# A change to a kernel

A Trainium2 kernel in raw Bass. Each change is traced through the code before it is run; then its result is given, and at the end why.

## The inputs

From the reference program:

~~~python
D_MODEL = 1024
BATCH = 1
SEQ = 256
DEPTH = 2
N_A_LAYERS = DEPTH // 2
RET_HEADS = D_MODEL // 256
RET_DK = 256
RET_DV = 512
RET_CHUNK = 128
ATT_HEADS = D_MODEL // 128
ATT_HD = 128
MOBA_BLOCK = 256
MOBA_TOPK = 3
MOBA_QCHUNK = 16
D_FF = 2816
N_EXPERTS = 8
MOE_TOP_K = 2
D_FF_EXPERT = 3584
ALPHA = (2 * DEPTH) ** 0.25
BETA = (8 * DEPTH) ** -0.25
LN_EPS = 1e-5
GN_EPS = 1e-6
NEG_INF = -1e30
kernel_name = 'hybrid_retnet_moba_yoco_moe'
_drawn_inputs = setup_inputs
def setup_inputs(seed: int = 0) -> dict:
    key = jax.random.key(seed)
    ks = jax.random.split(key, 16)
    D = D_MODEL
    n_a = N_A_LAYERS
    n_b = DEPTH - n_a
    n_dense = (DEPTH + 1) // 2
    n_moe = DEPTH // 2
    qk_w = RET_HEADS * RET_DK
    v_w = RET_HEADS * RET_DV
    def nrm(k, shape, scale):
        return jax.random.normal(k, shape, jnp.float32) * scale
    x = nrm(ks[0], (BATCH, SEQ, D), 1.0)
    ln_g = 1.0 + nrm(ks[1], (DEPTH, 2, D), 0.02)
    ln_b = nrm(ks[2], (DEPTH, 2, D), 0.02)
    col_scale = jnp.concatenate([jnp.ones((2 * qk_w,), jnp.float32),
                                 jnp.full((v_w,), BETA, jnp.float32),
                                 jnp.ones((v_w,), jnp.float32)])
    ret_w_in = nrm(ks[3], (n_a, D, 2 * qk_w + 2 * v_w), D ** -0.5) * col_scale
    ret_gn_g = 1.0 + nrm(ks[4], (n_a, v_w), 0.02)
    ret_gn_b = nrm(ks[5], (n_a, v_w), 0.02)
    ret_w_out = nrm(ks[6], (n_a, v_w, D), BETA * v_w ** -0.5)
    kv_scale = jnp.concatenate([jnp.ones((D,), jnp.float32), jnp.full((D,), BETA, jnp.float32)])
    kv_w = nrm(ks[7], (D, 2 * ATT_HEADS * ATT_HD), D ** -0.5) * kv_scale
    moba_w_q = nrm(ks[8], (n_b, D, ATT_HEADS * ATT_HD), D ** -0.5)
    moba_w_out = nrm(ks[9], (n_b, ATT_HEADS * ATT_HD, D), BETA * D ** -0.5)
    ffn_w_in = nrm(ks[10], (n_dense, D, 2 * D_FF), D ** -0.5)
    ffn_w_out = nrm(ks[11], (n_dense, D_FF, D), BETA * D_FF ** -0.5)
    moe_router = nrm(ks[12], (n_moe, D, N_EXPERTS), D ** -0.5)
    moe_w_in = nrm(ks[13], (n_moe, N_EXPERTS, D, 2 * D_FF_EXPERT), D ** -0.5)
    moe_w_out = nrm(ks[14], (n_moe, N_EXPERTS, D_FF_EXPERT, D), BETA * D_FF_EXPERT ** -0.5)
    return {'x': x, 'ln_g': ln_g, 'ln_b': ln_b,
            'ret_w_in': ret_w_in, 'ret_gn_g': ret_gn_g, 'ret_gn_b': ret_gn_b, 'ret_w_out': ret_w_out,
            'kv_w': kv_w, 'moba_w_q': moba_w_q, 'moba_w_out': moba_w_out,
            'ffn_w_in': ffn_w_in, 'ffn_w_out': ffn_w_out,
            'moe_router': moe_router, 'moe_w_in': moe_w_in, 'moe_w_out': moe_w_out}
def setup_inputs(seed=0):
    import zlib
    import numpy as np
    out = dict(_drawn_inputs(seed))
    spreads = {}
    factors = {'ret_gn_g': 7.605, 'ret_gn_b': 8.0}
    for name, (base, spread) in spreads.items():
        noise = np.random.default_rng([zlib.crc32(name.encode()), seed]).standard_normal(out[name].shape)
        drawn = base * np.exp(spread * noise) if base else spread * noise
        out[name] = __import__('jax').numpy.asarray(drawn.astype(out[name].dtype))
    for name, factor in factors.items():
        out[name] = (out[name] * factor).astype(out[name].dtype)
    return out
~~~

## The kernel

This version passes the check below. Parts that the changes do not touch are left out, as marked.

~~~python
import math
from contextlib import ExitStack
import concourse.bass as bass
import concourse.mybir as mybir
ALU = mybir.AluOpType
ACT = mybir.ActivationFunctionType
AX = mybir.AxisListType
F32 = mybir.dt.float32
F32R = mybir.dt.float32r
U32 = mybir.dt.uint32
I32 = mybir.dt.int32
P = 128
BANK = 512
RAW = 6
SPLIT = 3
# ... lines 16 to 23 left out
def build(nc, x, ln_g, ln_b, ret_w_in, ret_gn_g, ret_gn_b, ret_w_out, kv_w, moba_w_q, moba_w_out,
          ffn_w_in, ffn_w_out, moe_router, moe_w_in, moe_w_out, out):
    _, SEQ, D = x.shape
    T = SEQ // P
    KD = D // P
    DEPTH = ln_g.shape[0]
    ALPHA = (2 * DEPTH) ** 0.25
    RH = D // 256
    VW = ret_w_out.shape[1]
    DV = VW // RH
    RIN = ret_w_in.shape[2]
    AH = D // P
    FF = ffn_w_out.shape[1]
    FB = 256
    NFB = FF // FB
# ... lines 39 to 42 left out
    U_RET_IN = 0
    U_RET_OUT = U_RET_IN + RIN // BANK * 2
    U_FFN = U_RET_OUT + VW // P // 2
    U_KVQ = U_FFN + 3 * NFB
# ... lines 47 to 74 left out
        pair, b, j = phase // (2 * (LAST + 1)), phase // 2 % (LAST + 1), 2 * (phase // (2 * (LAST + 1))) + phase % 2
# ... lines 76 to 103 left out
    Y_AT = {END[j, "out", LAST]: j for j in range(JOBS - 1)}
    SCATTER_AT = {END[j, "out", LAST] + (4 + 4 * t if j < JOBS - 2 else 3 + 3 * t): (j, t) for j in range(JOBS - 1) for t in range(T)}
# ... lines 106 to 113 stand in the diff
    kv_in = kv_w.rearrange("(k p) n -> p k n", p=P)
    q_in = moba_w_q.rearrange("a (k p) n -> p (a k) n", p=P)
# ... lines 116 to 119 left out
    moe_out = moe_w_out.rearrange("a e (k p) n -> p (a e k) n", p=P)
    router_in = moe_router.rearrange("a (k p) n -> p (a k) n", p=P)
# ... lines 122 to 127 stand in the diff
    ctx = ExitStack()
    with ctx:
        def sem(name):
            return ctx.enter_context(nc.semaphore(name))
        map_at = [(nc.sbuf_base + 31) // 32 * 32]
        def place(name, shape, dt=F32, at=None):
            size = (math.prod(shape[1:]) * 4 + 31) // 32 * 32
            line = ALIGN if size >= ALIGN else 32
            start = (map_at[0] + line - 1) // line * line if at is None else at
            assert start + size <= nc.sbuf_usable_end, name
            if at is None:
                map_at[0] = start + size
            return nc.alloc_sbuf_tensor_at(name, shape, dt, offset=start), start
        raw, _ = place("raw", [P, RAW, UNIT])
        whi, _ = place("whi", [P, SPLIT, UNIT], F32R)
        wlo, _ = place("wlo", [P, SPLIT, UNIT], F32R)
        h, _ = place("h", [P, T, D])
# ... lines 145 to 150 stand in the diff
        neg_mean, _ = place("neg_mean", [P, T])
        square_sum, _ = place("square_sum", [P, T])
        std, _ = place("std", [P, T])
        spare, _ = place("spare", [P, 1])
        rstd, _ = place("rstd", [P, T])
        router, _ = place("router", [P, KD, EX])
        iota_expert, _ = place("iota_expert", [P, EX])
        area = map_at[0]
        qkT, _ = place("qkT", [P, 2 * KD, SEQ])
        zT_hi, zT_at = place("zT_hi", [P, VW // P, SEQ], F32R)
        vals, vals_at = place("vals", [P, RH, T, DV])
        zT_lo, _ = place("zT_lo", [P, VW // P, SEQ], F32R, at=vals_at)
        gated, _ = place("gated", [P, RH, T, DV])
        decay, _ = place("decay", [P, RH, SEQ])
        attT, _ = place("attT", [P, 2, 3 * P])
        gn, _ = place("gn", [P, 2, 2, DV])
        normed, _ = place("normed", [P, T, DV])
        gstats, _ = place("gstats", [P, T, 6])
        gmv, _ = place("gmv", [P, T, 2])
        gstd, _ = place("gstd", [P, T])
        grstd, _ = place("grstd", [P, T])
        map_at[0] = area
        ln_gb, ln_gb_at = place("ln_gb", [P, 2, D])
        ones, _ = place("ones", [P, P])
        before, _ = place("before", [P, P])
        iota_slot, _ = place("iota_slot", [P, P])
        iota_twice, _ = place("iota_twice", [P, 2, HALF])
        merge, _ = place("merge", [P, HALF])
        key_low, _ = place("key_low", [P, EX])
        capacity, _ = place("capacity", [P, EX])
        key_limit, _ = place("key_limit", [P, EX])
# ... lines 182 to 184 left out
        centred, _ = place("centred", [P, T, D], at=shared)
        act2, _ = place("act2", [P, 2 * FB])
        hid2, _ = place("hid2", [P, 2 * FB])
        fT_hi, _ = place("fT_hi", [P, 2, 2, SEQ], F32R)
        fT_lo, _ = place("fT_lo", [P, 2, 2, SEQ], F32R)
        att_v, _ = place("att_v", [P, D // BANK, T, BANK])
        kqT, _ = place("kqT", [P, 2 * KD, SEQ])
        prob, _ = place("prob", [P, T, AH, SEQ])
        pT, _ = place("pT", [P, 2, 3 * P])
        neg_max, _ = place("neg_max", [P, T, AH])
        psum_p, _ = place("psum_p", [P, T, AH])
        inv_p, _ = place("inv_p", [P, T, AH])
        map_at[0] = shared
        h_hi, _ = place("h_hi", [P, T, D], F32R)
        h_lo, _ = place("h_lo", [P, T, D], F32R)
# ... lines 200 to 202 left out
        ln_last, _ = place("ln_last", [P, 2, D], at=xT_at)
        whi_more, _ = place("whi_more", [P, UNIT], F32R, at=ln_gb_at)
        xg_again, _ = place("xg_again", [P, KD, 2, P], F32R, at=ln_gb_at)
        wlo_more, _ = place("wlo_more", [P, UNIT], F32R)
        xg_small = [place(f"xg_small{i}", [P, KD, P], F32R)[0] for i in range(2)]
        act4, act4_at = place("act4", [P, W])
        rows4, _ = place("rows4", [P, W], at=act4_at)
        act_small, _ = place("act_small", [P, BANK], at=past_at)
        gT_hi, gT_at = place("gT_hi", [P, 8, P], F32R)
        gT_last, _ = place("gT_last", [P, 8, P], F32R, at=gT_at)
        gT_lo, gT_lo_at = place("gT_lo", [P, 8, P], F32R)
        gT_small, gT_small_at = place("gT_small", [P, 8, P], F32R)
        y_hi_last, _ = place("y_hi_last", [P, D], F32R, at=gT_lo_at)
        y_lo_last, _ = place("y_lo_last", [P, D], F32R, at=gT_small_at)
        sel, _ = place("sel", [P, 2, T, 2 * P], F32R)
        selT = [place(f"selT{i}", [P, T * P], F32R)[0] for i in range(2)]
        logits, _ = place("logits", [P, T, EX])
        top, _ = place("top", [P, T, 8])
        top_i, _ = place("top_i", [P, T, 8], U32)
        top_f, _ = place("top_f", [P, 2, T])
        hot, _ = place("hot", [P, 2, T, EX])
        hot_w, _ = place("hot_w", [P, 2, T, EX])
        member, _ = place("member", [P, T, EX])
        two, _ = place("two", [P, 4, T])
        slot_expert, _ = place("slot_expert", [P, T, EX])
        gate_expert, _ = place("gate_expert", [P, T, EX])
        slot_of, _ = place("slot_of", [P, T, 2 * EX])
        gate_of, _ = place("gate_of", [P, T, 1 + EX])
        key, _ = place("key", [P, EX])
        key_sorted, _ = place("key_sorted", [P, EX])
        expert_at, _ = place("expert_at", [P, EX], U32)
        expert_f, _ = place("expert_f", [P, EX])
        is_at, _ = place("is_at", [P, EX, EX])
        by_position, _ = place("by_position", [P, T, EX, EX])
        excess, _ = place("excess", [P, EX])
        most, _ = place("most", [P, 1])
        over, _ = place("over", [P, 1], I32)
        more_raw, _ = place("more_raw", [P, MRAW - RAW, UNIT])
        ps = ctx.enter_context(nc.psum_tensor("ps", [P, 8, BANK], F32))
# ... lines 242 to 249 left out
        gn_landed = [sem(f"gn_landed{i}") for i in range(RH)]
# ... lines 251 to 256 left out
        decay_exp = sem("decay_exp")
        decay_ready = sem("decay_ready")
# ... lines 259 to 264 stand in the diff
        ret_y = sem("ret_y")
        gn_var = sem("gn_var")
# ... lines 267 to 279 left out
        f_silu = sem("f_silu")
        f_mul = sem("f_mul")
        fT_done = sem("fT_done")
        fT_hi_done = sem("fT_hi_done")
        fT_lo_done = sem("fT_lo_done")
# ... lines 285 to 289 left out
        scores_read = sem("scores_read")
# ... lines 291 to 339 left out
            return u + RAW * r
        def unit_done(eng, u, r):
# ... lines 342 to 349 stand in the diff
            if u >= RAW or not isinstance(r, int):
                sp.wait_ge(lo_done, number(u - back + 1, r))
            dst = raw[:, u % RAW, :].rearrange("p (k n) -> p k n", k=rows)
            sp.dma_start(dst, src).then_inc(landed[u % RAW], 16)
# ... lines 354 to 356 left out
        def write_hi(act, u, r, src):
            if u >= SPLIT:
                act.wait_ge(unit_used, number(u - SPLIT + 1, r))
            nc.scalar.activation(whi[:, u % SPLIT, :], src, ACT.Copy).then_inc(hi_done, 1)
        def split_lo(dve, u, r=0):
            write_lo(dve, u, r, raw[:, u % RAW, :])
        def write_lo(dve, u, r, src):
            dve.wait_ge(hi_done, number(u + 1, r))
            nc.vector.tensor_tensor(wlo[:, u % SPLIT, :], src,
                                    whi[:, u % SPLIT, :].bitcast(F32), ALU.subtract).then_inc(lo_done, 1)
# ... lines 367 to 409 left out
        block = ctx.enter_context(nc.Block())
# ... lines 411 to 485 left out
        def _(pool):
# ... lines 487 to 509 left out
            pool.wait_ge(decay_exp, RH)
            pool.affine_select(out=decay[:, :, :], in_=decay[:, :, :], compare_op=ALU.is_ge, fill=0.0, base=0,
                               pattern=[[0, RH], [1, SEQ]], channel_multiplier=-1).then_inc(decay_ready, 1)
            for head in range(RH):
                for t in range(T):
# ... lines 515 to 517 left out
                    pool.tensor_tensor(g, g, normed[:, t, :], ALU.mult).then_inc(z_ready, 1)
                if head + 2 < RH:
                    load_gn(head + 2)
            pool.wait_ge(score_done, RH)
# ... lines 522 to 532 left out
            for t in range(T):
                pool.affine_select(out=past[:, t, :], in_=past[:, t, :], compare_op=ALU.is_ge, fill=NEVER,
                                   base=t * P, pattern=[[-1, SEQ]], channel_multiplier=1).then_inc(tables, 1)
            pool.iota(iota_twice[:, :, :], pattern=[[0, 2], [1, HALF]], base=1, channel_multiplier=0,
                      allow_small_or_imprecise_dtypes=True).then_inc(moe_tables, 1)
            pool.tensor_tensor(merge[:, :], ident[:, 0:HALF], ident[:, HALF:P], ALU.add).then_inc(moe_tables, 1)
# ... lines 539 to 550 left out
            def select(q, t, small, position):
                if small:
                    dst, table = sel[:, q % 2, t, P:2 * P], iota_twice[:, :, :].rearrange("p a n -> p (a n)")
                else:
                    dst, table = sel[:, q % 2, t, 0:P], iota_slot[:, :]
# ... lines 556 to 566 left out
        @block.scalar
        def _(act):
            def drain_xT(n, t):
                for g in (2 * t, 2 * t + 1):
                    c = 4 * (g % 2)
                    act.wait_ge(filled, FILLED_XT[n] + g + 1)
                    nc.scalar.activation(xT_hi[:, c:c + 4, t * P:(t + 1) * P], bank(x_bank(n, t) + g % 2, 4),
                                         ACT.Copy).then_inc(act_drained, 1)
# ... lines 575 to 583 stand in the diff
                nc.scalar.activation(zT_hi[:, 4 * head:4 * head + 4, t * P:(t + 1) * P], bank(7, 4),
                                     ACT.Copy).then_inc(zT_hi_done, 1)
# ... lines 586 to 590 left out
            def norm_std(n, t):
                act.wait_ge(ln_square, T * n + t + 1)
                nc.scalar.activation(std[:, t:t + 1], square_sum[:, t:t + 1], ACT.Sqrt, scale=1.0 / D,
# ... lines 594 to 622 left out
            for head in range(RH):
                nc.scalar.activation(decay[:, head, :], decay[:, head, :], ACT.Exp,
                                     scale=math.log1p(-2.0 ** (-5 - head))).then_inc(decay_exp, 1)
            drain_xT(0, 0)
            drain_xT(0, 1)
            for i in range(PIECES):
                w = slice(i * UNIT // PIECES, (i + 1) * UNIT // PIECES)
                act.wait_ge(first_piece[i] if i < PIECES - 1 else landed[0], 16)
                nc.scalar.activation(whi[:, 0, w], raw[:, 0, w], ACT.Copy).then_inc(first_hi if i < PIECES - 1 else hi_done, 1)
            for u in range(1, AHEAD):
# ... lines 633 to 641 stand in the diff
            for s in range(12):
                u, c = U_RET_IN + QK_UNITS + 4 + s, 2 + s // 2
                if s % 2 == 1 and c < RH:
                    drain_block(u, 0, vals[:, c, 0, :], 2 + 2 * (c % 2))
                elif s % 2 == 1:
                    unit_done(act, u, 0)
                    nc.scalar.activation(gated[:, c - RH, :, :], ps[:, 2 + 2 * (c % 2):4 + 2 * (c % 2), :],
                                         ACT.Silu).then_inc(silu_g, 1)
# ... lines 650 to 652 left out
                if s >= 2 and s % 2 == 0 and (s - 2) // 2 < RH:
                    act.wait_ge(gn_var, T * ((s - 2) // 2 + 1))
                    nc.scalar.activation(gstd[:, :], gmv[:, :, 1], ACT.Sqrt, bias=eps[:, 1:2]).then_inc(gn_std, 1)
            for u in range(U_RET_OUT, U_FFN - AHEAD):
                if u < U_RET_OUT + T:
                    drain_zT_hi(T * (RH - 1) + u - U_RET_OUT)
                split_hi(act, u + AHEAD)
            norm_between(0, U_FFN)
            def drain_fT(b, buf=0):
                if b is None:
                    act.wait_ge(fT_done, 1)
                    nc.scalar.activation(fT_hi[:, buf], bank(2, 2), ACT.Copy).then_inc(fT_hi_done, 1)
                else:
                    act.wait_ge(f_mul, b + 1)
                    nc.scalar.activation(fT_hi[:, buf].rearrange("p c n -> p (c n)"), hid2[:, :],
                                         ACT.Copy).then_inc(fT_hi_done, 1)
            def ffn_pair(r, first=False, last=False):
                for half in range(2):
                    u, b = U_FFN + 2 + 3 * half, 2 * r + half + 1
# ... lines 672 to 683 stand in the diff
                                 ACT.Silu).then_inc(f_silu, 1)
            split_hi(act, U_FFN + 1 + AHEAD)
            ffn_pair(0, first=True)
# ... lines 687 to 689 left out
            norm_between(1, U_KVQ)
            def copy_pT(head):
                act.wait_ge(pT_done, head + 1)
                nc.scalar.activation(pT[:, 0, :], ps[:, 6, 0:3 * P], ACT.Copy).then_inc(pT_act, 1)
            for s in range(12):
                u, pair = U_KVQ + s, (s - 2) // 2
                if s == 11:
                    copy_pT(0)
# ... lines 698 to 705 stand in the diff
                    split_hi(act, u + AHEAD)
            for pair in range(AH // 2):
                if pair + 1 < AH // 2:
# ... lines 709 to 712 left out
                nc.scalar.activation(xT_hi[:, 2 * pair:2 * pair + 2, :], bank(pair % 2, 2),
                                     ACT.Copy).then_inc(oT_hi_done, 1)
                if pair == 2:
                    split_hi(act, U_ATT_OUT + AHEAD)
            def drain_router_xT(t):
                act.wait_ge(filled, FILLED_XT[3] + 2 * t + 1)
                nc.scalar.activation(xT[:, 0:4, t * P:(t + 1) * P], bank(6, 4), ACT.Copy).then_inc(act_drained, 1)
            def split_h(t):
                act.wait_ge(h_ready, T * 2 + t + 1)
                nc.scalar.activation(h_hi[:, t, :], h[:, t, :], ACT.Copy).then_inc(h_hi_done, 1)
# ... lines 723 to 735 left out
            def copy_first():
                for g in (0, 2):
                    act.wait_ge(gathered_first, g + 1)
                    nc.scalar.activation(xg_big[0][:, 2 * g:2 * g + 2, :, :].rearrange("p k s n -> p (k s n)"),
                                         ps[:, 4 + g, :], ACT.Copy).then_inc(first_act, 1)
            def moe_hi(n):
                if n < MOE_UNITS:
                    moe_landed(act, n)
                    if n != SPLIT:
                        act.wait_ge(unit_used, U_MOE + n - (MSPLIT if n > SPLIT else SPLIT) + 1)
                    nc.scalar.activation(moe_split(n)[0], moe_raw(n), ACT.Copy).then_inc(hi_done, 1)
            def again_hi(p, i):
                if i < JOB_UNITS:
                    again_landed(act, p, i)
                    act.wait_ge(unit_used, U_AGAIN + i - SPLIT + 1 + JOB_UNITS * p)
                    nc.scalar.activation(whi[:, i % SPLIT, :], raw[:, i % RAW, :], ACT.Copy).then_inc(hi_done, 1)
            def moe_unit_done(n):
                act.wait_ge(unit_used, U_MOE + n + 1)
            def silu_gate(half):
                nc.scalar.activation(act4[:, half * BANK:(half + 1) * BANK], ps[:, half, :], ACT.Silu).then_inc(big_silu, 1)
            def hidden_hi(half, at):
                nc.scalar.activation(gT_hi[:, 4 * half:4 * half + 4, :], bank(at, 4), ACT.Copy).then_inc(big_hi, 1)
            def copy_rows(n):
                if n in GATE_AT:
# ... lines 760 to 762 left out
                    for half in range(BLOCK_UNITS[b] // 2):
                        nc.scalar.activation(rows4[:, half * BANK:(half + 1) * BANK], ps[:, half, :],
                                             ACT.Copy).then_inc(gate_copied, 1)
                if n in UP_AT:
# ... lines 767 to 769 left out
                    for half in range(BLOCK_UNITS[b] // 2):
                        nc.scalar.activation(rows4[:, half * BANK:(half + 1) * BANK], ps[:, 2 + half, :],
                                             ACT.Copy).then_inc(up_copied, 1)
# ... lines 773 to 783 left out
            def small_drains(n):
                if n in GATE_TURN_AT:
# ... lines 786 to 790 left out
                    nc.scalar.activation(act_small[:, 0:w], ps[:, 0, 0:w], ACT.Silu).then_inc(small_silu, 1)
# ... lines 792 to 799 left out
            def copy_selT(j, at):
                act.wait_ge(selT_done, j + 1)
                nc.scalar.activation(selT[1 if at == 7 else j % 2][:, :], ps[:, at, 0:T * P], ACT.Copy).then_inc(selT_ready, 1)
            def copy_first_small():
                for g in range(2):
                    act.wait_ge(gathered, g + 1)
                    nc.scalar.activation(xg_small[0][:, 4 * g:4 * g + 4, :], bank(6 + g, 4),
                                         ACT.Copy).then_inc(small_copied, 1)
            def copy_gathered(pair, k):
                src = ps[:, 1, 0:2 * (P + HALF)].rearrange("p (s n) -> p s n", s=2)
                act.wait_ge(gathered, gathers(pair) + k + 1)
                nc.scalar.activation(xg_big[pair % 2][:, k, :, :], src[:, :, 0:P], ACT.Copy).then_inc(big_copied, 1)
                nc.scalar.activation(xg_small[pair % 2][:, k, :].rearrange("p (s n) -> p s n", s=2), src[:, :, P:P + HALF],
                                     ACT.Copy).then_inc(small_copied, 1)
            def drain_y(done, at, to):
                act.wait_ge(unit_used, done)
                for half in range(2):
                    nc.scalar.activation(to[:, half * BANK:(half + 1) * BANK], ps[:, at + half, :],
                                         ACT.Copy).then_inc(y_hi_done, 1)
# ... lines 819 to 821 left out
            for n in range(MOE_UNITS):
# ... lines 823 to 828 left out
                if n in (1, 5):
# ... lines 830 to 832 left out
                    nc.scalar.activation(h[:, n // 5, :], h[:, n // 5, :], ACT.Copy, scale=ALPHA).then_inc(h_scaled, 1)
# ... lines 834 to 845 left out
            with act.If(more > 0):
                with act.Fori(0, JOBS) as p:
                    for k in range(KD):
                        act.wait_ge(gathered, GATHERS + k + 1 + KD * p)
                        nc.scalar.activation(xg_again[:, k, :, :].rearrange("p s n -> p (s n)"), ps[:, 7, 0:2 * P],
                                             ACT.Copy).then_inc(big_copied, 1)
# ... lines 852 to 871 left out
        def _(dve):
# ... lines 873 to 877 left out
            def lo_of(dst, src, hi):
                return nc.vector.tensor_tensor(dst, src, hi.bitcast(F32), ALU.subtract)
            def drain_xT(n, t):
                for g in (2 * t, 2 * t + 1):
                    c = 4 * (g % 2)
                    dve.wait_ge(act_drained, DR_XT[n] + g + 1)
                    lo_of(xT_lo[:, c:c + 4, t * P:(t + 1) * P], bank(x_bank(n, t) + g % 2, 4),
                          xT_hi[:, c:c + 4, t * P:(t + 1) * P]).then_inc(dve_drained, 1)
# ... lines 886 to 894 stand in the diff
                        dve.wait_ge(tile0_summed, n + 1)
                    else:
                        unit_done(dve, LAST_SUM[n], 0)
                    then(nc.vector.scalar_tensor_tensor(out=h[:, t, :], in0=h[:, t, :], scalar=ALPHA,
                                                        in1=ps[:, 2 + 2 * t:4 + 2 * t, :].rearrange("p b n -> p (b n)"),
                                                        op0=ALU.mult, op1=ALU.add, accum_out=row_sum[:, t:t + 1]))
                nc.vector.tensor_scalar(neg_mean[:, t:t + 1], row_sum[:, t:t + 1], -1.0 / D, None,
                                        ALU.mult).then_inc(ln_mean, 1)
# ... lines 903 to 905 left out
                then(nc.vector.scalar_tensor_tensor(out=centred[:, t, :], in0=h[:, t, :], scalar=neg_mean[:, t:t + 1],
                                                    in1=(ln_last if n == 3 else ln_gb)[:, 0, :], op0=ALU.add, op1=ALU.mult))
            def norm_end(n, t):
# ... lines 909 to 911 left out
                for c in range(0, D, w):
                    nc.vector.scalar_tensor_tensor(out=h[:, t, c:c + w], in0=centred[:, t, c:c + w],
                                                   scalar=rstd[:, t:t + 1], in1=(ln_last if n == 3 else ln_gb)[:, 1, c:c + w],
                                                   op0=ALU.mult, op1=ALU.add).then_inc(h_ready, 1)
# ... lines 916 to 928 left out
            for i in range(PIECES):
# ... lines 930 to 934 left out
                lo_of(wlo[:, 0, w], raw[:, 0, w], whi[:, 0, w]).then_inc(first_lo if i < PIECES - 1 else lo_done, 1)
            for u in range(1, AHEAD):
# ... lines 937 to 945 stand in the diff
            def decayed(head):
                dve.wait_ge(score_done, head + 1)
# ... lines 948 to 951 left out
                for a, b, c in ((0, SEQ, 0), (SEQ, SEQ + P, 0)):
                    nc.vector.scalar_tensor_tensor(out=attT[:, head % 2, a:b], in0=ps[:, 6, a:b],
                                                   scalar=256.0 ** -0.5, in1=decay[:, head, c:c + b - a],
                                                   op0=ALU.mult, op1=ALU.mult).then_inc(att_ready, 1)
# ... lines 956 to 960 left out
            def group_norm(head):
# ... lines 962 to 964 left out
                for t in range(T):
                    if head >= 1:
                        dve.wait_ge(z_ready, T * (head - 1) + t + 1)
                    nc.vector.scalar_tensor_tensor(out=normed[:, t, :], in0=ps[:, t, :],
                                                   scalar=gmv[:, t, 0:1], in1=gn[:, head % 2, 0, :],
                                                   op0=ALU.subtract, op1=ALU.mult).then_inc(y_read, 1)
                    dve.wait_ge(y_read, T * head + t + 1)
                    nc.vector.scalar_tensor_tensor(out=normed[:, t, :], in0=normed[:, t, :],
                                                   scalar=grstd[:, t:t + 1], in1=gn[:, head % 2, 1, :],
                                                   op0=ALU.mult, op1=ALU.add).then_inc(norm_ready, 1)
# ... lines 975 to 995 left out
            for u in range(U_RET_OUT, U_FFN - AHEAD):
                if u < U_RET_OUT + T:
                    drain_zT_lo(T * (RH - 1) + u - U_RET_OUT)
                split_lo(dve, u + AHEAD)
            norm_between(0, U_FFN)
            def drain_fT(b, buf=0):
                if b is None:
                    dve.wait_ge(fT_hi_done, 1)
                    lo_of(fT_lo[:, buf], bank(2, 2), fT_hi[:, buf]).then_inc(fT_lo_done, 1)
                else:
                    dve.wait_ge(fT_hi_done, b + 1)
                    lo_of(fT_lo[:, buf].rearrange("p c n -> p (c n)"), hid2[:, :],
                          fT_hi[:, buf].rearrange("p c n -> p (c n)")).then_inc(fT_lo_done, 1)
            def ffn_pair(r, first=False, last=False):
                for half in range(2):
# ... lines 1011 to 1026 stand in the diff
                                    act2[:, :].rearrange("p (t n) -> p t n", t=T), ps[:, 0:2, FB:2 * FB],
                                    ALU.mult).then_inc(f_mul, 1)
            split_lo(dve, U_FFN + 1 + AHEAD)
            ffn_pair(0, first=True)
# ... lines 1031 to 1033 left out
            norm_between(1, U_KVQ)
            def scores(pair):
                dve.wait_ge(s_done, pair + 1)
                for t in range(T):
                    w = P * (t + 1)
                    for i in range(2):
# ... lines 1040 to 1046 stand in the diff
                for t in range(T):
                    ins = nc.vector.tensor_reduce(neg_max[:, t, 2 * pair:2 * pair + 2],
                                                  prob[:, t, 2 * pair:2 * pair + 2, 0:P * (t + 1)], AX.X, ALU.max,
                                                  negate=True)
                ins.then_inc(max_ready, 1)
            def probabilities(pair):
                dve.wait_ge(p_exp, 2 * T * (pair + 1))
                then(nc.vector.reciprocal(inv_p[:, :, 2 * pair:2 * pair + 2], psum_p[:, :, 2 * pair:2 * pair + 2]))
                for t in range(T):
                    for head in (2 * pair, 2 * pair + 1):
                        p = prob[:, t, head, 0:P * (t + 1)]
                        ins = nc.vector.tensor_scalar(p, p, inv_p[:, t, head:head + 1], None, ALU.mult)
# ... lines 1059 to 1063 left out
            for s in range(12):
                u, pair = U_KVQ + s, (s - 3) // 2
                if s == 11:
# ... lines 1067 to 1074 stand in the diff
                    scores((s - 4) // 2)
                elif s >= 5:
                    probabilities((s - 5) // 2)
            for pair in range(AH // 2):
# ... lines 1079 to 1083 left out
                lo_of(xT_lo[:, 2 * pair:2 * pair + 2, :], bank(pair % 2, 2),
                      xT_hi[:, 2 * pair:2 * pair + 2, :]).then_inc(oT_lo_done, 1)
            split_lo(dve, U_ATT_OUT + AHEAD)
            def drain_router_xT(t):
                dve.wait_ge(filled, FILLED_XT[3] + 2 * t + 2)
                nc.vector.tensor_copy(xT[:, 4:8, t * P:(t + 1) * P], bank(7, 4)).then_inc(dve_drained, 1)
# ... lines 1090 to 1103 left out
            def experts_of(t):
# ... lines 1105 to 1112 left out
                nc.vector.tensor_tensor(member[:, t, :], hot[:, 0, t, :], hot[:, 1, t, :], ALU.add).then_inc(member_ready, 1)
# ... lines 1114 to 1122 left out
            def again_lo(p, i):
                if i < JOB_UNITS:
                    dve.wait_ge(hi_done, U_AGAIN + i + 1 + JOB_UNITS * p)
                    lo_of(wlo[:, i % SPLIT, :], raw[:, i % RAW, :], whi[:, i % SPLIT, :]).then_inc(lo_done, 1)
# ... lines 1127 to 1279 left out
        def _(pe):
            def passes(dst, a_hi, a_lo, b_hi, b_lo, start, stop):
                pe.matmul(dst, a_hi, b_hi, start=start, stop=False, skip_group_check=True)
                pe.matmul(dst, a_hi, b_lo, start=False, stop=False, skip_group_check=True)
                return pe.matmul(dst, a_lo, b_hi, start=False, stop=stop, skip_group_check=True)
            def unit_ready(u, r=0):
                pe.wait_ge(lo_done, number(u + 1, r))
            def transposes_x(n, t):
# ... lines 1288 to 1292 left out
                if t == 1:
                    if n in (1, 2):
                        pe.wait_ge(dve_drained, DR_XT[n] + 2)
                    elif n == 3:
                        drained(DR_XT[n] + 1)
# ... lines 1298 to 1302 left out
            def xT_ready(n, t):
                pe.wait_ge(dve_drained, DR_XT[n] + 2 * t + 2)
# ... lines 1305 to 1319 left out
            def column_unit(u, r, at):
                if u > 0:
                    unit_ready(u, r)
                for c in range(2):
                    for k in range(KD):
                        if u == 0 and c == 0 and k % (KD // PIECES) == 0:
                            if k < KD - KD // PIECES:
                                pe.wait_ge(first_lo, k // (KD // PIECES) + 1)
# ... lines 1328 to 1335 stand in the diff
                pe.wait_ge(dve_drained, n)
            def out_product(u, r, a_hi, a_lo, first, last_k):
                unit_ready(u, r)
                for t in range(T):
                    last = out_product_tile(u, t, a_hi, a_lo, first, last_k)
                last.then_inc(unit_used, 1)
            def out_product_tile(u, t, a_hi, a_lo, first, last_k, chunks=(0, 1)):
                tok = slice(t * P, (t + 1) * P)
                for c in chunks:
                    for half in range(2):
                        w = slice((2 * c + half) * BANK, (2 * c + half + 1) * BANK)
                        last = passes(ps[:, 2 + 2 * t + half, :], a_hi[:, c, tok], a_lo[:, c, tok],
# ... lines 1348 to 1370 left out
            for t in range(T):
                transposes_x(0, t)
# ... lines 1373 to 1385 stand in the diff
            for i in range(QK_UNITS, QK_UNITS + 4):
                ret_row_unit(i)
            def ret_scores(head):
                q, k = 2 * head, KD + 2 * head
                for c in range(2):
                    pe.matmul(ps[:, 6, 0:SEQ], qkT[:, k + c, 0:P], qkT[:, q + c, :],
                              start=(c == 0), stop=(c == 1))
                for c in range(2):
                    last = pe.matmul(ps[:, 6, SEQ:SEQ + P], qkT[:, k + c, P:SEQ], qkT[:, q + c, P:SEQ],
# ... lines 1395 to 1426 left out
            pe.wait_ge(silu_g, RH)
# ... lines 1428 to 1432 left out
            pe.wait_ge(zT_lo_done, T * (RH - 1))
# ... lines 1434 to 1456 left out
            def transposes_f():
                pe.wait_ge(f_mul, 1)
                for c in range(2):
                    for t in range(T):
                        at = t * FB + c * P
                        last = pe.transpose(ps[:, 2, (2 * c + t) * P:(2 * c + t + 1) * P],
                                            hid2[:, at:at + P], ident[:, :])
                last.then_inc(fT_done, 1)
# ... lines 1465 to 1474 stand in the diff
            first_block(1, U_FFN, ffn_in_tile)
            ffn_pair(0, first=True)
# ... lines 1477 to 1479 left out
            pe.wait_ge(fT_lo_done, NFB - 1)
            out_product_end([U_KVQ - 2, U_KVQ - 1], [(fT_hi[:, i], fT_lo[:, i]) for i in range(2)], 2,
# ... lines 1482 to 1495 stand in the diff
            def transposes_p(head):
                pe.wait_ge(p_ready, head // 2 + 1)
                for c, piece in enumerate((prob[:, 0, head, 0:P], prob[:, 1, head, 0:P], prob[:, 1, head, P:SEQ])):
                    last = pe.transpose(ps[:, 6 + head % 2, c * P:(c + 1) * P], piece, ident[:, :])
# ... lines 1500 to 1515 stand in the diff
                return xT_hi[:, 2 * i:2 * i + 2], xT_lo[:, 2 * i:2 * i + 2]
            for head in range(AH):
# ... lines 1518 to 1525 stand in the diff
                o = ps[:, pair % 2, (head % 2) * SEQ:(head % 2 + 1) * SEQ]
                v = slice((head % 4) * P, (head % 4 + 1) * P)
                pe.matmul(o, att_v[:, head // 4, 0, v], pT[:, head % 2, 0:SEQ], start=True, stop=False,
                          skip_group_check=True)
                last = pe.matmul(o[:, P:SEQ], att_v[:, head // 4, 1, v], pT[:, head % 2, SEQ:SEQ + P],
                                 start=False, stop=True, skip_group_check=True)
                if head % 2 == 1:
                    last.then_inc(o_done, 1)
                if head + 2 < AH:
# ... lines 1535 to 1538 left out
            pe.wait_ge(oT_lo_done, AH // 2 - 1)
# ... lines 1540 to 1543 left out
            for t in range(T):
# ... lines 1545 to 1548 left out
                drained(DR_XT[3] + t + 1)
# ... lines 1550 to 1558 left out
            pe.matmul(ps[:, 3, 0:EX], before[:, :], member[:, 1, :], start=False, stop=True,
                      skip_group_check=True).then_inc(rank_done, 1)
# ... lines 1561 to 1781 left out
~~~

## The check

Each version is built for the chip and then run in the instruction-level simulator with its race detector on. The run must end, and the outputs must be finite and agree with the reference within bounds. A version can fail by a data race, a semaphore race, a deadlock, NaN or inf, wrong values, a read of memory that it has not written, or a refusal by the build. The simulator fills memory that was never written with NaN and refuses most reads of bytes that still belong to an earlier tile.

## Change 1, to the kernel above

~~~diff
--- before.py
+++ after.py
@@ -106,8 +106,7 @@
     ADD_AT = {n + 1: jt for n, jt in SCATTER_AT.items()}
     FIRST_GATHER = 5
     assert len(GATHER_AT) == KD * (JOBS // 2 - 1) and max(ADD_AT) == len(STREAM) and max(SMALL_LO_AT) < len(STREAM)
-    QK_DRAINED = 4 + RH
-    DR_XT = [0, QK_DRAINED + RH, QK_DRAINED + RH + 4, QK_DRAINED + RH + 14]
+    DR_XT = [0, 4 + RH, 4 + RH + 4, 4 + RH + 10]
     FILLED_XT = [0, 4, 8, 12]
     ret_in = ret_w_in.rearrange("a (k p) n -> p (a k) n", p=P)
     ret_out = ret_w_out.rearrange("a (k p) n -> p (a k) n", p=P)
@@ -122,6 +121,7 @@
     x_rows = x.rearrange("b (t p) d -> p (b t) d", p=P)
     out_rows = out.rearrange("b (t p) d -> p (b t) d", p=P)
     KVQ_DRAINED = DR_XT[2] + 4
+    WIDE_BANKS = [(2, 3), (4, 5), (6, 7)]
     LAST_SUM = [U_FFN - 1, U_KVQ - 1, U_MOE - 1]
     IN_SLOTS = 24
     QK_UNITS = 8
@@ -145,6 +145,7 @@
         xT_hi, xT_at = place("xT_hi", [P, KD, SEQ], F32R)
         xT_lo, _ = place("xT_lo", [P, KD, SEQ], F32R)
         xT, _ = place("xT", [P, KD, SEQ], at=xT_at)
+        xT_both, _ = place("xT_both", [P, 2, KD, SEQ], F32R, at=xT_at)
         ident, _ = place("ident", [P, P])
         eps, _ = place("eps", [P, 2])
         row_sum, _ = place("row_sum", [P, T])
@@ -259,6 +260,12 @@
         filled = sem("filled")
         act_drained = sem("act_drained")
         dve_drained = sem("dve_drained")
+        wide_low = sem("wide_low")
+        wide_summed = sem("wide_summed")
+        gate_low = sem("gate_low")
+        gate_summed = sem("gate_summed")
+        up_low = sem("up_low")
+        up_summed = sem("up_summed")
         score_done = sem("score_done")
         att_ready = sem("att_ready")
         silu_g = sem("silu_g")
@@ -342,8 +349,8 @@
             eng.wait_ge(unit_used, number(u + 1, r))
         def bank(n, k):
             return ps[:, n, :].rearrange("p (k n) -> p k n", k=k)
-        def score_banks(pair):
-            return [(0, 1), (6, 7), (0, 1), (4, 5)][pair]
+        def wide(n, low):
+            return ps[:, n:n + 2, low * SEQ:(low + 1) * SEQ]
         def x_bank(n, t):
             return 0 if n == 0 and t == 1 else 6
         def load_unit(sp, u, r, src, rows, back=RAW):
@@ -575,9 +582,10 @@
             def drain_block(u, r, dst, at):
                 unit_done(act, u, r)
                 nc.scalar.activation(dst, ps[:, at, :], ACT.Copy).then_inc(act_drained, 1)
-            def drain_columns(u, dst, at):
+            def copy_low(u, dst, at, scale=1.0):
                 unit_done(act, u, 0)
-                nc.scalar.activation(dst, bank(at, 2), ACT.Copy).then_inc(act_drained, 1)
+                nc.scalar.activation(dst.rearrange("p (c n) -> p c n", c=2), wide(at, 1), ACT.Copy,
+                                     scale=scale).then_inc(wide_low, 1)
             def drain_zT_hi(n):
                 head, t = n // T, n % T
                 act.wait_ge(zT_done, n + 1)
@@ -633,9 +641,11 @@
                 split_hi(act, u)
             for i in range(QK_UNITS + 4):
                 u = U_RET_IN + i
-                if i < QK_UNITS and i % 2 == 0:
-                    drain_columns(u, qkT[:, i:i + 2, :], 2 + i % 4)
-                elif i >= QK_UNITS and i % 2 == 1:
+                if i < QK_UNITS:
+                    if i >= 2:
+                        act.wait_ge(wide_summed, i - 1)
+                    copy_low(u, normed[:, i % 2, :], WIDE_BANKS[i % 3][0])
+                elif i % 2 == 1:
                     block = (i - QK_UNITS) // 2
                     drain_block(u, 0, vals[:, block, 0, :], 2 + 2 * (block % 2))
                 split_hi(act, u + AHEAD)
@@ -672,12 +682,23 @@
                     split_hi(act, u + AHEAD, r)
                     drain_fT(None if first and half == 0 else b - 1)
                     unit_done(act, u, r)
-                    nc.scalar.activation(act2[:, :], ps[:, 6 * (1 - half), :], ACT.Silu).then_inc(f_silu, 1)
+                    act.wait_ge(f_mul, b)
+                    nc.scalar.activation(act2[:, :].rearrange("p (c n) -> p c n", c=2), wide(6, 1),
+                                         ACT.Copy).then_inc(gate_low, 1)
+                    act.wait_ge(gate_summed, b)
+                    nc.scalar.activation(act2[:, :], act2[:, :], ACT.Silu).then_inc(f_silu, 1)
                     if last and half == 1:
+                        low_up(u, b, r)
                         drain_fT(b, 1)
                     split_hi(act, u + 1 + AHEAD, r)
                     if not (last and half == 1):
+                        low_up(u, b, r)
                         split_hi(act, u + 2 + AHEAD, r)
+            def low_up(u, b, r):
+                unit_done(act, u + 1, r)
+                act.wait_ge(fT_lo_done, b)
+                nc.scalar.activation(hid2[:, :].rearrange("p (c n) -> p c n", c=2), wide(0, 1),
+                                     ACT.Copy).then_inc(up_low, 1)
             split_hi(act, U_FFN + AHEAD)
             unit_done(act, U_FFN + 1, 0)
             nc.scalar.activation(act2[:, :].rearrange("p (t n) -> p t n", t=T), ps[:, 0:2, 0:FB],
@@ -698,8 +719,10 @@
                     exps(3)
                 if s in (1, 11):
                     drain_block(u, 0, att_v[:, s // 6, 0, :], 2)
-                elif 2 <= s < 10 and s % 2 == 0:
-                    drain_columns(u, kqT[:, 2 * pair:2 * pair + 2, :], 4)
+                elif 2 <= s < 10:
+                    if s >= 4:
+                        act.wait_ge(wide_summed, QK_UNITS + s - 3)
+                    copy_low(u, (act2, hid2)[s % 2][:, :], 4 + 2 * (s % 2), P ** -0.5 if s % 2 else 1.0)
                 if s in (5, 7, 9):
                     exps((s - 5) // 2)
                 if s < 11:
@@ -886,9 +909,11 @@
             def drain_block(u, r, dst, at):
                 unit_done(dve, u, r)
                 nc.vector.tensor_copy(dst, ps[:, at, :]).then_inc(dve_drained, 1)
-            def drain_columns(u, dst, at, scale):
-                unit_done(dve, u, 0)
-                nc.vector.tensor_scalar(dst, bank(at, 2), scale, None, ALU.mult).then_inc(dve_drained, 1)
+            def add_low(n, dst, low, at, scale=1.0):
+                dve.wait_ge(wide_low, n + 1)
+                nc.vector.scalar_tensor_tensor(out=dst, in0=wide(at, 0), scalar=scale,
+                                               in1=low.rearrange("p (c n) -> p c n", c=2),
+                                               op0=ALU.mult, op1=ALU.add).then_inc(wide_summed, 1)
             def norm_mean(n, t):
                 if n < 3:
                     if t == 0:
@@ -937,9 +962,10 @@
                 split_lo(dve, u)
             for i in range(QK_UNITS + 4):
                 u = U_RET_IN + i
-                if i < QK_UNITS and i % 2 == 1:
-                    drain_columns(u, qkT[:, KD + i - 1:KD + i + 1, :], 2 + i % 4, 1.0)
-                elif i >= QK_UNITS and i % 2 == 1:
+                if i < QK_UNITS:
+                    at = KD * (i % 2) + i // 2 * 2
+                    add_low(i, qkT[:, at:at + 2, :], normed[:, i % 2, :], WIDE_BANKS[i % 3][0])
+                elif i % 2 == 1:
                     block = (i - QK_UNITS) // 2
                     drain_block(u, 0, vals[:, block, 1, :], 3 + 2 * (block % 2))
                 split_lo(dve, u + AHEAD)
@@ -1011,16 +1037,24 @@
                     u, b = U_FFN + 2 + 3 * half, 2 * r + half + 1
                     split_lo(dve, u + AHEAD, r)
                     drain_fT(None if first and half == 0 else b - 1)
-                    unit_done(dve, u + 1, r)
-                    dve.wait_ge(f_silu, b + 1)
-                    dve.wait_ge(fT_lo_done, b)
-                    nc.vector.tensor_tensor(hid2[:, :], act2[:, :], ps[:, 6 * (1 - half) + 1, :],
-                                            ALU.mult).then_inc(f_mul, 1)
+                    dve.wait_ge(gate_low, b)
+                    add_part(act2, 6).then_inc(gate_summed, 1)
                     if last and half == 1:
+                        multiply(b)
                         drain_fT(b, 1)
                     split_lo(dve, u + 1 + AHEAD, r)
                     if not (last and half == 1):
+                        multiply(b)
                         split_lo(dve, u + 2 + AHEAD, r)
+            def add_part(part, at):
+                part = part[:, :].rearrange("p (c n) -> p c n", c=2)
+                return nc.vector.tensor_tensor(part, part, wide(at, 0), ALU.add)
+            def multiply(b):
+                dve.wait_ge(up_low, b)
+                add_part(hid2, 0).then_inc(up_summed, 1)
+                dve.wait_ge(up_summed, b)
+                dve.wait_ge(f_silu, b + 1)
+                nc.vector.tensor_tensor(hid2[:, :], act2[:, :], hid2[:, :], ALU.mult).then_inc(f_mul, 1)
             split_lo(dve, U_FFN + AHEAD)
             dve.wait_ge(f_silu, 1)
             nc.vector.tensor_tensor(hid2[:, :].rearrange("p (t n) -> p t n", t=T),
@@ -1040,7 +1074,7 @@
                         head = 2 * pair + i
                         ins = nc.vector.scalar_tensor_tensor(out=prob[:, t, head, 0:w], in0=past[:, t, 0:w],
                                                              scalar=-2.0 ** (-8.0 / AH * (head + 1)),
-                                                             in1=ps[:, score_banks(pair)[1 - t], i * w:(i + 1) * w],
+                                                             in1=ps[:, 1 - t, i * w:(i + 1) * w],
                                                              op0=ALU.mult, op1=ALU.add)
                 ins.then_inc(scores_read, 1)
                 dve.wait_ge(scores_read, pair + 1)
@@ -1067,8 +1101,10 @@
                     copy_pT(1)
                 if s in (1, 11):
                     drain_block(u, 0, att_v[:, s // 6, 1, :], 3)
-                elif 3 <= s < 10 and s % 2 == 1:
-                    drain_columns(u, kqT[:, AH + 2 * pair:AH + 2 * pair + 2, :], 5, P ** -0.5)
+                elif 2 <= s < 10:
+                    at = AH * (s % 2) + (s - 2) // 2 * 2
+                    add_low(QK_UNITS + s - 2, kqT[:, at:at + 2, :], (act2, hid2)[s % 2][:, :], 4 + 2 * (s % 2),
+                            P ** -0.5 if s % 2 else 1.0)
                 if s < 11:
                     split_lo(dve, u + AHEAD)
                 if s >= 4 and s % 2 == 0:
@@ -1328,8 +1364,10 @@
                             else:
                                 unit_ready(0)
                         w = slice(k * FB + c * P, k * FB + (c + 1) * P)
-                        last = passes(ps[:, at, c * SEQ:(c + 1) * SEQ], whi[:, u % SPLIT, w], wlo[:, u % SPLIT, w],
-                                      xT_hi[:, k, :], xT_lo[:, k, :], k == 0, k == KD - 1)
+                        pe.matmul(ps[:, at + c, :].rearrange("p (s n) -> p s n", s=2), whi[:, u % SPLIT, w],
+                                  xT_both[:, :, k, :], start=k == 0, stop=False, skip_group_check=True)
+                        last = pe.matmul(ps[:, at + c, SEQ:2 * SEQ], wlo[:, u % SPLIT, w], xT_hi[:, k, :],
+                                         start=False, stop=k == KD - 1, skip_group_check=True)
                 last.then_inc(unit_used, 1)
             def drained(n):
                 pe.wait_ge(act_drained, n)
@@ -1373,13 +1411,15 @@
             warm_up(WARM[1])
             xT_ready(0, 1)
             for i in range(QK_UNITS):
-                if i >= 4:
-                    pe.wait_ge((act_drained, dve_drained)[i % 2], 4 + (i - 4) // 2 + 1)
-                column_unit(U_RET_IN + i, 0, 2 + i % 4)
+                if i >= len(WIDE_BANKS):
+                    pe.wait_ge(wide_summed, i - len(WIDE_BANKS) + 1)
+                column_unit(U_RET_IN + i, 0, WIDE_BANKS[i % 3][0])
             def ret_row_unit(i):
                 block = (i - QK_UNITS) // 2
-                if i % 2 == 0 and block < RH + 2:
-                    drained(4 + RH - 2 + block + 1)
+                if i % 2 == 0 and block < 2:
+                    pe.wait_ge(wide_summed, QK_UNITS - 1 + block)
+                elif i % 2 == 0 and block < RH + 2:
+                    drained(4 + block - 1)
                 elif i % 2 == 0:
                     pe.wait_ge(silu_g, block - RH - 1)
                 project_unit(U_RET_IN + i, 0, i % 2, (2 + 2 * (block % 2), 3 + 2 * (block % 2)))
@@ -1465,10 +1505,15 @@
             def ffn_pair(r, first=False, last=False):
                 for half in range(2):
                     u, b = U_FFN + 2 + 3 * half, 2 * r + half + 1
-                    column_unit(u, r, 6 * (1 - half))
+                    if not (first and half == 0):
+                        pe.wait_ge(gate_summed, b - 1)
+                    column_unit(u, r, 6)
                     if first and half == 0:
                         transposes_f()
-                    column_unit(u + 1, r, 6 * (1 - half) + 1)
+                        pe.wait_ge(f_mul, 1)
+                    else:
+                        pe.wait_ge(up_summed, b - 1)
+                    column_unit(u + 1, r, 0)
                     if not (last and half == 1):
                         pe.wait_ge(fT_lo_done, b)
                         out_product(u + 2, r, fT_hi[:, 0], fT_lo[:, 0], first and half == 0, False)
@@ -1482,14 +1527,14 @@
                             (fT_lo_done, NFB))
             first_block(2, U_KVQ, lambda u, part, t: project_tile(u, part, t, 2 + t))
             def att_scores(pair):
-                drained(KVQ_DRAINED + 1 + pair + 1)
-                if pair == 2:
-                    pe.wait_ge(scores_read, 1)
+                pe.wait_ge(wide_summed, QK_UNITS + 2 * pair + 2)
+                if pair >= 1:
+                    pe.wait_ge(scores_read, pair)
                 for t in (1, 0):
                     w = P * (t + 1)
                     for i in range(2):
                         head = 2 * pair + i
-                        last = pe.matmul(ps[:, score_banks(pair)[1 - t], i * w:(i + 1) * w],
+                        last = pe.matmul(ps[:, 1 - t, i * w:(i + 1) * w],
                                          kqT[:, AH + head, t * P:(t + 1) * P], kqT[:, head, 0:w],
                                          start=True, stop=True)
                 last.then_inc(s_done, 1)
@@ -1500,16 +1545,15 @@
                 last.then_inc(pT_done, 1)
             for pair in range(AH // 2):
                 if pair >= 1:
-                    pe.wait_ge(act_drained, KVQ_DRAINED + 1 + pair)
+                    pe.wait_ge(wide_summed, QK_UNITS + 2 * pair - 1)
                 column_unit(U_KVQ + 2 + 2 * pair, 0, 4)
                 if pair >= 1:
                     att_scores(pair - 1)
-                column_unit(U_KVQ + 3 + 2 * pair, 0, 5)
+                column_unit(U_KVQ + 3 + 2 * pair, 0, 6)
             for part in range(2):
                 project_unit(U_KVQ + 10 + part, 0, part, (2, 3))
                 if part == 0:
                     att_scores(AH // 2 - 1)
-                    pe.wait_ge(scores_read, 2)
                     transposes_p(0)
                     transposes_p(1)
             def oT_chunks(i):
@@ -1518,8 +1562,8 @@
                 pe.wait_ge((pT_act, pT_dve)[head % 2], head // 2 + 1)
                 pair = head // 2
                 if head == 4:
-                    drained(KVQ_DRAINED + AH // 2 + 2)
-                if head == 2:
+                    drained(KVQ_DRAINED + 2)
+                if head == 0:
                     pe.wait_ge(scores_read, AH // 2)
                 if head % 2 == 0 and pair >= 2:
                     pe.wait_ge(oT_lo_done, pair - 1)
~~~

### Trace

1. Hunks in order.
- Constants: `QK_DRAINED` goes; `DR_XT` becomes [0, 8, 12, 18] (RH = 4); `KVQ_DRAINED` = 16; `WIDE_BANKS` is new.
- `xT_both` [P, 2, KD, SEQ] F32R is placed at `xT_at`, over `xT_hi` and `xT_lo`.
- Six new semaphores; `score_banks` is replaced by `wide(n, low)`, which covers banks n and n+1.
- ACT: `copy_low` into `normed`, `act2`, `hid2`; FFN copies from banks 6,7 and 0,1; `low_up`.
- DVE: `add_low`, `add_part`, `multiply`; scores read from banks 0,1.
- PE: `column_unit` uses two banks and two matmuls per k; new waits in the QK loop, `ret_row_unit`, `ffn_pair`, `att_scores` and the KVQ loop; a `scores_read` wait is removed and another moved.

2. `xT_both`: is it written before it is read? `xT_hi` is 8·256·4 = 8192 bytes and `xT_lo` follows it. The value of `ALIGN` is left out. In raw Bass these are fixed addresses, written by `drain_xT` under the old names and ordered by `xT_ready`. The moving operand is 2×256 = 512 columns, one bank.

3. Arithmetic. Columns 0:256 of bank at+c collect whi·x_hi; columns 256:512 collect whi·x_lo + wlo·x_hi. `start=k == 0` covers the whole bank and sets every bit, so later matmuls add. The drain gives scale·high + scale·low, with one PSUM input per DVE instruction. These are the three products of `passes`.

4. Drain counts. xT(0) gives 4, the vals blocks 8, xT(1) 12, xT(2) 16, the two `att_v` drains 17 and 18. This agrees with `DR_XT[3]` = 18 and `drained(KVQ_DRAINED + 2)`.

5. QK loop. Banks for i = 0..7: 2, 4, 6, 2, 4, 6, 2, 4. PE at i = 3 waits `wide_summed` ≥ 1, the add of unit 0. At i = 7 it waits 5, the add of unit 4. ACT reuses `normed[:, i % 2]` after `wide_summed` ≥ i−1, the add of unit i−2. DVE waits `wide_low` ≥ i+1, so ACT and DVE never share a bank. Banks 6,7 at i = 2 held x tile 0; `xT_ready(0, 1)` waits `dve_drained` ≥ 4 first.

6. Row units. Block 0 (banks 2,3) waits `wide_summed` ≥ 7, unit 6. Block 1 (banks 4,5) waits 8, unit 7; this also precedes `ret_scores` on bank 6 and its reads of `qkT`. Block 2 waits `drained(5)`, block 0's drains. Block 5 waits 8, block 3's. All match.

7. FFN gate. For b = 1 the column unit on banks 6,7 has no wait of its own; these banks held xT(1), and `first_block` is left out. For b ≥ 2 PE waits `gate_summed` ≥ b−1. ACT overwrites `act2` after `f_mul` ≥ b, the product that last read it. Silu waits `gate_summed` ≥ b, and `multiply` waits `f_silu` ≥ b+1.

8. FFN up. PE on banks 0,1 waits `f_mul` ≥ 1 at b = 1, then `up_summed` ≥ b−1. `low_up` overwrites `hid2` after `fT_lo_done` ≥ b. At b = 1 that follows `fT_hi_done` 1, `fT_done` 1 and the transposes of `hid2`. At b = 2 it is the DVE read of block 1, itself after ACT's read. Is there a cycle? `low_up(b)` needs unit u+1, which needs `split_hi(u+1)` from an earlier trip and `up_summed` b−1. `multiply(b)` needs only `up_low` b and `f_silu`. `out_product(u+2)` needs `fT_lo_done` b, given early in the trip. The chain closes without a cycle.

9. KVQ, bank 4. Units at s = 2, 4, 6, 8 write banks 4,5. The add at s raises `wide_summed` to 8+s−1. Pair 1 (s = 4) waits `QK_UNITS + 2 * pair - 1` = 9, the add of s = 2. Pair 3 waits 13, the add of s = 6. Correct.

10. KVQ, bank 6. Pair 1: `att_scores(0)` waits 10, the add of s = 3, before s = 5 writes 6,7. Pair 3: `att_scores(2)` waits 14, the add of s = 7. Pair 0 writes 6,7 after `first_block(2, ...)`, which is left out. `att_scores(3)` waits 16, the add of s = 9, before `transposes_p` writes 6 and 7; this replaces the removed wait.

11. Score banks 0,1. `att_scores(pair)` waits `scores_read` ≥ pair. DVE runs `scores(0)` at s = 4, after the add of s = 4, which needs only unit s = 4, issued before `att_scores(0)`. `scores(3)` runs at s = 10. The output matmuls wait `scores_read` ≥ 4 at head 0. `transposes_p(0)` needs `p_ready` 1, given at s = 5. No cycle appears.

12. `act2` and `hid2` as KVQ staging. For s ≥ 4 ACT waits `QK_UNITS + s - 3`: s = 4 gives 9, the add of s = 2. At s = 2 and 3, are the FFN readers done? The last is DVE's `drain_fT(b, 1)`, raising `fT_lo_done`. `out_product_end` takes `(fT_lo_done, NFB)`, and NFB = 11.

13. Does 11 reach that last read? Counts: `drain_fT(None)` at b = 1 gives 1, the drain at trip b gives b, b = 10 gives 10, and the final `drain_fT(10, 1)` gives 11. PE waits on it before the KVQ units, and `copy_low` waits `unit_done` on a later unit. The overwrite is ordered.

14. Last trip, b = 10. ACT: `low_up`, then `drain_fT(10, 1)` waits `f_mul` ≥ 11. DVE: `multiply(10)` gives 11, then the low drain waits `fT_hi_done` ≥ 11. Consistent.

15. Same-engine neighbours. On DVE, `add_part(hid2, 0)` is followed by `dve.wait_ge(up_summed, b)`. On ACT, the `act2` copy reaches Silu through `gate_low` and `gate_summed`. `normed` returns to `group_norm`, which reads `ps[:, t, :]`, output produced after `wide_summed` 8; those lines are partly left out. The `xT_hi` rewrite by the oT drain follows `o_done`, after all column units.

16. Unit slots. `split_hi(u)` waits `unit_used` ≥ u−2. In the QK loop, `copy_low(i)` precedes `split_hi(i + AHEAD)`, and PE needs only earlier adds. In the FFN, `low_up` waits unit u+1 before `split_hi(u+2+AHEAD)`; with AHEAD at most SPLIT−1 the wait is met. The value of `AHEAD` is left out.

17. Weighing. No printed line leads to a fault: bank reuse, staging reuse and counts each close on a wait. The riskiest new access is the s = 5 column unit writing banks 6,7 while DVE may still add s = 3. It is closed by `pe.wait_ge(wide_summed, QK_UNITS + 2 * pair + 2)` in `att_scores(0)`. Remaining risk lies in the alignment under `xT_both` and the unprinted first blocks. The version is expected to pass.

Verdict before the run: it passes the check (chance of passing: 77 in 100).

### Result

The version read memory that it had not written, or went out of bounds.

~~~text
RuntimeError: Attempt to read data for sbuf tensor xT_both_56 (id: 13) accessed memory that's potentially conflicting with
  - xT_hi_53 (line 140, 
~~~

## Trying a fix

The message, which is cut after `xT_hi_53 (line 140, `, says that a read through tensor `xT_both_56` met bytes that still belong to `xT_hi_53`. `drain_xT` writes the high parts through `xT_hi` and the low parts through `xT_lo`. The changed `column_unit` then reads both through `xT_both[:, :, k, :]`. Trace step 2 took the equal fixed addresses for enough, but the check follows the tensor that wrote the bytes, and nothing ever writes under the name `xT_both`. The line set off by the change is `xT_both, _ = place(..., at=xT_at)`. A repair that keeps the joint read has to give writers and the joint reader one tensor. Allocating `xT_both` and making `xT_hi` and `xT_lo` its two slices mends every user at once and keeps the 512-column matmul. The other staging, in `normed`, `act2` and `hid2`, is written and read under one name each.

~~~diff
--- before.py
+++ after.py
@@ -143,8 +143,7 @@
         wlo, _ = place("wlo", [P, SPLIT, UNIT], F32R)
         h, _ = place("h", [P, T, D])
-        xT_hi, xT_at = place("xT_hi", [P, KD, SEQ], F32R)
-        xT_lo, _ = place("xT_lo", [P, KD, SEQ], F32R)
+        xT_both, xT_at = place("xT_both", [P, 2, KD, SEQ], F32R)
+        xT_hi, xT_lo = xT_both[:, 0, :, :], xT_both[:, 1, :, :]
         xT, _ = place("xT", [P, KD, SEQ], at=xT_at)
-        xT_both, _ = place("xT_both", [P, 2, KD, SEQ], F32R, at=xT_at)
         ident, _ = place("ident", [P, P])
         eps, _ = place("eps", [P, 2])
~~~

The drains now write slices of the tensor that `column_unit` reads, so the refused read no longer crosses tensors. The two halves take 8192 bytes each per partition, 16384 in all, so the space total does not grow. The new risk is a left-out line that needs `xT_hi` or `xT_lo` as a tensor and not as a slice, or a later write through `xT` that now overlays half of one tensor. A wait hidden behind the early stop may also be missing, though the printed counts close. A pass is likely. Chance of passing: 80 in 100.

The patched version passed the check.

The run confirms that one tensor with two slices satisfies the check (the patched version was not run on a chip), and that no second fault lay behind the first. For any power-of-two `ALIGN`, whose value is left out, the addresses and accesses stay the same, so the patch likely only quiets the check. It adds no wait and gives up no part of the change. No printed line shows another place to mend. That the slices mend "every user" guesses at left-out lines.

## Why change 1 failed

The rule comes from the check: the simulator refuses most reads under one tensor of bytes that still belong to another, whatever semaphores order the accesses. Before the change each half was read under the name that had written it. `xT`, placed at the same address, was safe because `drain_router_xT` writes it under its own name.

Likely only the checker objects: the waits order the read after the drains, and `place` puts `xT_lo` directly behind `xT_hi` for any power-of-two `ALIGN`, whose value is left out (not run on a chip).

The trace in hindsight. Step 2 asked the right question, "is it written before it is read?", and closed it wrongly: "In raw Bass these are fixed addresses, written by `drain_xT` under the old names and ordered by `xT_ready`." It saw that the writes use the old names, then assumed that a shared address and a wait satisfy the simulator.

The printed code showed otherwise. `place` returns a new `alloc_sbuf_tensor_at` tensor on each call, and in the printed lines `xT_both` appears only as a matmul input.

Step 17 is false in "No printed line leads to a fault"; it put the risk under `xT_both` on alignment, not on ownership. The counts of steps 4, 5 and 9 hold, and the patched version keeps those lines.

To carry over. When a change places a new tensor at the address of existing ones to read their data, for example as one wider operand, check that every byte read was last written under the new name. If it was last written under an old one, the simulator refuses most such reads regardless of waits; one allocation with the old names as slices of it avoids this.
